# A change to a kernel

A Trainium2 kernel in raw Bass. Each change is traced through the code before it is run; then its result is given, and at the end why.

## The inputs

From the reference program:

~~~python
D_MODEL = 1024
BATCH = 1
SEQ = 256
DEPTH = 2
CHUNK = 64
N_A = DEPTH // 2
N_B = DEPTH - N_A
N_DENSE = (DEPTH + 1) // 2
N_MOE = DEPTH // 2
GMLP_CHUNK = 128
A_FFN = 6 * D_MODEL
A_HALF = A_FFN // 2
A_GROUPS = 8
A_GROUP_DIM = A_HALF // A_GROUPS
B_HEAD_DIM = 64
B_HEADS = D_MODEL // B_HEAD_DIM
Q_BLOCK = 128
D_FF = ((8 * D_MODEL // 3 + 255) // 256) * 256
N_EXPERTS = 8
TOP_K = 2
D_EXPERT = 7 * D_MODEL // 2
RMS_EPS = 1e-6
NEG_INF = -1e30
HEAD_DIM = 64
ROT_DIM = HEAD_DIM // 4
ROPE_THETA = 500000.0
DIL_GROUPS = ((128, 1), (512, 4), (2048, 16))
HEADS_PER_DIL_GROUP = 2
N_HEADS_A = len(DIL_GROUPS) * HEADS_PER_DIL_GROUP
N_HEADS_B = 6
N_HEADS_M = 4
MOBA_BLOCK = 256
MOBA_TOPK = 3
MOBA_Q_CHUNK = 32
N_MEM = 256
D_FF_2 = 4 * D_MODEL
N_BRANCH = 3
WIDTH_A = N_HEADS_A * HEAD_DIM
WIDTH_A_OUT = HEADS_PER_DIL_GROUP * HEAD_DIM
WIDTH_B = N_HEADS_B * HEAD_DIM
WIDTH_M = N_HEADS_M * HEAD_DIM
D_IN = 3 * WIDTH_A + 3 * WIDTH_B + WIDTH_M + N_BRANCH * D_MODEL
def setup_inputs(seed=0):
    out = dict(first_inputs(seed))
    for name, value in second_inputs(seed + 1).items():
        if name != "x":
            out[name + "_2"] = value
    return out
def setup_inputs(seed=0):
    import zlib
    import numpy as np
    out = dict(_drawn_inputs(seed))
    spreads = {}
    factors = {'a_v_norm_g': 3.173,
     'kv_norm_g': 8.0,
     'kv_b_f': 3.658,
     'k_norm_g': 3.925,
     'b_norm_g': 4.478,
     'q_norm_g': 8.0,
     'norm_mix_2': 3.945,
     'norm_mem_2': 8.0}
    for name, (base, spread) in spreads.items():
        noise = np.random.default_rng([zlib.crc32(name.encode()), seed]).standard_normal(out[name].shape)
        drawn = base * np.exp(spread * noise) if base else spread * noise
        out[name] = jnp.asarray(drawn.astype(out[name].dtype))
    for name, factor in factors.items():
        out[name] = (out[name] * factor).astype(out[name].dtype)
    return out
~~~

## The kernel

This version passes the check below. Parts that the changes do not touch are left out, as marked.

~~~python
from contextlib import ExitStack
import concourse.bass as bass
from concourse import mybir
F32 = mybir.dt.float32
F32R = mybir.dt.float32r
BF16 = mybir.dt.bfloat16
I32 = mybir.dt.int32
U32 = mybir.dt.uint32
ALU = mybir.AluOpType
ACT = mybir.ActivationFunctionType
AX = mybir.AxisListType
P = 128
S = 256
NT = S // P
D = 1024
KC = D // P
BANK = 512
EPS = 1e-6
DEPTH = 2
HD = 64
# ... lines 21 to 26 left out
HEADS = D // HD
N_EXP = 8
# ... lines 29 to 33 left out
W_A, W_B, W_M = 384, 384, 256
# ... lines 35 to 44 left out
C_ID, C_TRI, C_IOTA, C_ONES, C_COS = 0, 128, 256, 384, 640
# ... lines 46 to 50 left out
G_K, G_Q, G_BF, G_L = 48, 49, 50, 51
N_SML = G_L + DEPTH * 3 * KC
GATES = [0, 1, 4, 5, 2, 3]
QKVG = [("kv", 0), ("kv", 1), ("bi", 0), ("bi", 1), ("kv", 2), ("kv", 3), ("bi", 2), ("bi", 3)]
# ... lines 55 to 99 left out
T_NUM, T_BANK, T_PREV = {}, {}, {}
def number_fills():
    last = [None, None]
    for where, keys in (("first", T_FIRST), ("layer", T_LAYER)):
        if where == "layer":
            last = [None, None]
        for n, k in enumerate(keys):
            bank = k[-1] % 2
# ... lines 108 to 126 left out
def expert_units():
    keys = []
# ... lines 129 to 147 left out
def items_layer():
    out = []
    for t in range(NT):
        a = []
        for hh in range(H_A):
            tiles = []
            for g, (diag, off) in enumerate(((CAUSAL, NEAR), (D4, D4OFF), (D16, D16OFF))):
                head = 2 * g + hh
# ... lines 156 to 158 left out
             for h in range(H_B)]
        m = [(H_A + h, [(12 + h, 6 + h // 2, kt, ("m", h), None, None) for kt in range(NT)])
             for h in range(H_M)]
        if t == 0:
            out += [(t, a), (t, b)]
        else:
            out += [(t, a[0:1]), (t, a[1:2]), (t, b[0:3]), (t, b[3:6])]
# ... lines 166 to 173 stand in the diff
            w_layer, out):
    ctx = ExitStack()
    with ctx:
        def sb(name, shape, dt=F32):
            return ctx.enter_context(nc.sbuf_tensor(name, shape, dt))
        def sem(name):
            return ctx.enter_context(nc.semaphore(name))
        raw = sb("raw", [P, RING, UNIT])
# ... lines 182 to 185 left out
        x_hi = sb("x_hi", [P, KC, S], F32R)
        x_lo = sb("x_lo", [P, KC, S], F32R)
        t_hi = sb("t_hi", [P, KC, S], F32R)
        t_lo = sb("t_lo", [P, KC, S], F32R)
        gu = sb("gu", [P, NT, BANK])
        pr = sb("pr", [P, NT, BANK])
        arena = sb("arena", [P, 6 * NT * D])
        qz = sb("qz", [P, HEADS, S])
        kT = sb("kT", [P, KC, S])
        cst = sb("cst", [P, N_CST])
# ... lines 196 to 204 stand in the diff
        rs = sb("rs", [P, 2 * HEADS])
        rsn = sb("rsn", [P, len(LATE), NT])
        ssv = sb("ssv", [P, NT, NA])
        nmx = sb("nmx", [P, 2, 8])
        sums = sb("sums", [P, NT, HEADS])
        rsum = sb("rsum", [P, NT, HEADS])
        npass_i = sb("npass_i", [P, 1], I32)
        ident = cst[:, C_ID:C_ID + P]
# ... lines 213 to 215 left out
        ones = cst[:, C_ONES:C_ONES + P]
        ones2 = cst[:, C_ONES:C_ONES + S]
        mask_f = gu[:, :, :].rearrange("p t n -> p (t n)")[:, 0:N_MASK * P]
        def slab(n, width=NT * D, at=0):
            return arena[:, n * NT * D + at:n * NT * D + at + width]
        v_a = slab(0, NT * A_HALF).rearrange("p (t n) -> p t n", t=NT)
        gv_b = slab(3, A_HALF)
        wsT = slab(4, A_GROUPS * P, at=D).rearrange("p (g i) -> p g i", g=A_GROUPS)
        ws = slab(5, A_GROUPS * P).rearrange("p (g j) -> p g j", g=A_GROUPS)
        wsr = slab(5).rearrange("p (t g i) -> p t g i", t=NT, g=A_GROUPS)
        k_t = slab(0).rearrange("p (t n) -> p t n", t=NT)
        v_t = slab(1).rearrange("p (t n) -> p t n", t=NT)
# ... lines 228 to 238 stand in the diff
        dispg = slab(0, NT * SLOTS, at=D + 256).rearrange("p (t n) -> p t n", t=NT)
        comb = slab(0, S, at=D + 512)
        ye = slab(1, D)
        lg = slab(1, NT * 8, at=D).rearrange("p (t n) -> p t n", t=NT)
        mx8 = slab(1, NT * 8, at=D + 16).rearrange("p (t n) -> p t n", t=NT)
        mi8 = slab(1, NT * 8, at=D + 32).bitcast(U32).rearrange("p (t n) -> p t n", t=NT)
        mif = slab(1, NT * 8, at=D + 48).rearrange("p (t n) -> p t n", t=NT)
# ... lines 246 to 259 left out
        Y = ctx.enter_context(nc.psum_tensor("Y", [P, 4, BANK], F32))
        U = ctx.enter_context(nc.psum_tensor("U", [P, 2, BANK], F32))
        T = ctx.enter_context(nc.psum_tensor("T", [P, 2, BANK], F32))
# ... lines 263 to 266 left out
        def pair(n):
            return [U[:, t, :] for t in range(NT)] if n % 2 == 0 else [Y[:, t, :] for t in range(NT)]
        side = [Y[:, NT + t, :] for t in range(NT)]
# ... lines 270 to 279 left out
        s_rest = sem("s_rest")
# ... lines 281 to 284 left out
        s_wf = sem("s_wf")
        s_wr = sem("s_wr")
# ... lines 287 to 289 left out
        s_zero = sem("s_zero")
        s_bf = sem("s_bf")
# ... lines 292 to 295 left out
        t_filled = sem("t_filled")
        t_split = sem("t_split")
        t_done = sem("t_done")
# ... lines 299 to 303 left out
        proj_out = sem("proj_out")
        hid_act = sem("hid_act")
        hid_ready = sem("hid_ready")
        v_ready = sem("v_ready")
        sp_v = sem("sp_v")
        sp_a = sem("sp_a")
        h_done = sem("h_done")
        v_step = sem("v_step")
        f_diag = sem("f_diag")
# ... lines 313 to 318 stand in the diff
        p_turned = sem("p_turned")
        pT_a = sem("pT_a")
        pT_v = sem("pT_v")
        pv_done = sem("pv_done")
        gate_tile0 = sem("gate_tile0")
        bi_tile0 = sem("bi_tile0")
        o0_turned = sem("o0_turned")
# ... lines 326 to 330 left out
        r_wr = sem("r_wr")
# ... lines 332 to 361 left out
        def filled(key, l=None):
            n = T_NUM[key] + 1
            return n if l is None else l * N_TL + n
# ... lines 365 to 367 left out
        def proj(key, l=None):
            n = PROJ[key] + 1
            return n if l is None else l * N_PL + n
# ... lines 371 to 376 left out
        def xr_no(key, l=None):
            n = XRS[key] + 1
            return n if l is None else l * 2 + n
        def rs_no(key, l=None):
            n = LATE[key] + 1
            return n if l is None else l * 3 + n
        def h_no(stage, t, l=None):
            n = H_STAGE[stage] * NT + t + 1
            return n if l is None else l * (2 * NT) + n
# ... lines 386 to 391 stand in the diff
            return rsn[:, LATE[key], t:t + 1]
        def sums_no(key, l=None):
            n = ["ad", "fd", "bo", "wo", "md"].index(key) + 1
            return n if l is None else l * 2 + n
        def item_no(i, l=None):
            return i + 1 if l is None else l * N_I2 + N_I1 + i + 1
        def pj_no(br, t, l):
# ... lines 399 to 409 left out
        def _(sp):
            sp.dma_start(ident, cst_d[:, C_ID:C_ID + P]).then_inc(s_const, 16)
            sp.dma_start(h[:, 0, :], x[0, 0:P, :]).then_inc(s_x[0], 16)
            sp.dma_start(sml[:, :], sml_d).then_inc(s_const, 16)
            for u in range(N_FIRST):
                if u == 1:
                    sp.dma_start(h[:, 1, :], x[0, P:S, :]).then_inc(s_x[1], 16)
# ... lines 417 to 442 left out
                sp.wait_ge(xr_ready, xr_no("M") + DEPTH * 2 + t + 1)
                sp.dma_start(out[0, t * P:(t + 1) * P, :], xr[:, t, :]).then_inc(s_out, 16)
            sp.wait_ge(s_out, NT * 16)
        @block.gpsimd
        def _(pool):
            pool.wait_ge(loaded[1], 16)
            pool.dma_start(gv_b, gv_d.partition_broadcast(P)).then_inc(s_gv, 16)
# ... lines 450 to 457 stand in the diff
            pool.wait_ge(o_done, o_no(1, DEPTH - 1))
            pool.dma_start(gfin, gfin_d.partition_broadcast(P)).then_inc(s_gfin, 16)
        @block.scalar
        def _(act):
            at = [0]
            def hi(u, l=None):
                s = unit_slot(u)
                n = LANDED[u]
                act.wait_ge(loaded[s], n if l is None else l * (N_LAYER // RING * 16) + n)
                if u >= RING:
                    n = u + 1 - RING
                    act.wait_ge(unit_used, n if l is None else l * N_LAYER + n)
                act.activation(w_hi[:, s, :], raw[:, s, :], ACT.Copy).then_inc(hi_ready, 1)
            def ahead(key, l=None):
                end = N_FIRST if l is None else N_FIRST + N_LAYER
                while at[0] < min(UNITS[key] + AHEAD + 1, end):
                    hi(at[0], l)
                    at[0] += 1
# ... lines 476 to 480 left out
            def split_rows(name, dest, gain, l=None, groups=4, start=0):
                for g in range(start, groups):
                    act.wait_ge(t_filled, filled((name, g), l))
# ... lines 484 to 487 left out
                    else:
                        for i in range(4):
                            last = act.activation(dest[:, k0 + i, tok], T[:, b, i * P:(i + 1) * P], ACT.Copy,
                                                  scale=gain[:, k0 + i:k0 + i + 1])
# ... lines 492 to 500 left out
            def evac(key, dest, func, banks, norm, l=None):
# ... lines 502 to 505 left out
                last.then_inc(proj_out, 1)
# ... lines 507 to 529 left out
            def split_hidden(key, chunks, l=None):
                buf = key[1] % 2
                for b in range(chunks // 2):
                    k = (*key, b) if chunks == 4 else key
                    act.wait_ge(t_filled, filled(k, l))
                    d = t_hi[:, 4 * buf + 2 * b:4 * buf + 2 * b + 2, :]
                    act.activation(d.rearrange("p k n -> p (k n)"), T[:, T_BANK[k], :], ACT.Copy).then_inc(t_split, 1)
            def split_o0(dest, chunks, l=None):
                act.wait_ge(o0_turned, 1 if l is None else l + 2)
                for g in range(2):
                    k = slice(4 * g, min(4 * g + 4, chunks))
                    n = k.stop - k.start
                    act.activation(dest[:, k, 0:P], Y[:, g, 0:n * P].rearrange("p (k n) -> p k n", k=n),
                                   ACT.Copy).then_inc(o0_hi, 1)
            def softmax(items, beside, l=None):
                beside(-1)
                for i in range(-1, len(items)):
# ... lines 547 to 554 left out
                    act.wait_ge(mx_ready, item_no(i + 1, l))
# ... lines 556 to 562 left out
            def pT_copy(i, l):
                act.wait_ge(p_turned, item_no(i, l))
                act.activation(pT_sb[:, 0:BANK], U[:, 0, :], ACT.Copy).then_inc(pT_a, 1)
# ... lines 566 to 577 left out
            def spatial():
                for j in range(1, NT * A_GROUPS, 2):
                    t, g = j // A_GROUPS, j % A_GROUPS
                    act.wait_ge(t_filled, filled(("sp", j)))
                    act.activation(v_a[:, t, g * A_GD:(g + 1) * A_GD], T[:, T_BANK["sp", j], 0:A_GD], ACT.Identity,
                                   bias=sml[:, G_BT + g:G_BT + g + 1]).then_inc(sp_a, 1)
# ... lines 584 to 589 left out
            root("KV", NT)
            def evac_part(key, banks):
                name, c = key
                dest = {"kv": (k_t, v_t), "bi": (q_t, gate_t)}[name][c // 2]
                evac(key, lambda t: dest[:, t, c % 2 * BANK:(c % 2 + 1) * BANK],
                     ACT.Sigmoid if name == "bi" and c >= 2 else ACT.Copy, banks, "KV")
            evac_part(QKVG[0], pair(0))
            split_rows("nB", t_hi, gains(G_B), groups=2)
# ... lines 598 to 618 stand in the diff
                                   scale=late("KV", 0)).then_inc(gate_tile0, 1)
                if AHEAD1[i + 1]:
                    ahead(AHEAD1[i + 1])
            softmax(ITEMS1, beside1)
            ahead(("bi", 3, 1))
            act.wait_ge(unit_used, used(("bi", 3, 1)))
            act.activation(gate_t[:, 1, BANK:2 * BANK], side[1], ACT.Sigmoid, scale=late("KV", 1)).then_inc(proj_out, 1)
            split_rows("oT", x_hi, None, start=2)
# ... lines 627 to 629 left out
            act.activation(gw[:, :, 1:2], gw[:, :, 0:1], ACT.Exp).then_inc(r_exp, 1)
            act.wait_ge(unit_used, N_FIRST)
            act.sem_inc(e_used, RING)
            def gather_hi(e, b, n):
                act.wait_ge(e_gath, n)
                act.activation(x_hi[:, 4 * b:4 * b + 4, tokens(e)], Y[:, 3 - b, :].rearrange("p (k n) -> p k n", k=4),
                               ACT.Copy).then_inc(e_ghi, 1)
# ... lines 637 to 641 left out
            with act.Fori(0, npass) as ps:
# ... lines 643 to 647 left out
                def e_hi_next():
# ... lines 649 to 652 left out
                    act.activation(w_hi[:, s, :], e_raw(k), ACT.Copy).then_inc(e_hi, 1)
# ... lines 654 to 663 left out
                for g in range(N_STEP):
# ... lines 665 to 677 left out
                    act.activation(t_hi[:, 4 * (g % 2):4 * (g % 2) + 4, 0:SLOTS],
                                   T[:, g % 2, :].rearrange("p (k n) -> p k n", k=4), ACT.Copy).then_inc(e_thi, 1)
# ... lines 680 to 687 left out
            for l in range(DEPTH):
# ... lines 689 to 709 left out
                def ahead_gate(b):
                    key, hf = gate_unit(b)
# ... lines 712 to 738 left out
        def _(dve):
            at = [0]
            steps = [0]
            def order(ins):
                steps[0] += 1
                ins.then_inc(v_step, 1)
                dve.wait_ge(v_step, steps[0])
# ... lines 746 to 749 left out
            def ahead(key, l=None):
                end = N_FIRST if l is None else N_FIRST + N_LAYER
                while at[0] < min(UNITS[key] + AHEAD + 1, end):
                    lo(at[0], l)
                    at[0] += 1
# ... lines 755 to 797 left out
            def gated(key, other, l=None):
                if key != ("au", 0):
                    ahead((*key, 1), l)
                if key[1] > 0:
                    before = (key[0], key[1] - 1)
# ... lines 803 to 822 left out
            def split_hidden(key, chunks, l=None):
                buf = key[1] % 2
                for b in range(chunks // 2):
# ... lines 826 to 828 left out
                    dve.tensor_tensor(t_lo[:, sl, :].rearrange("p k n -> p (k n)"), T[:, T_BANK[k], :],
                                      t_hi[:, sl, :].rearrange("p k n -> p (k n)").bitcast(F32),
                                      ALU.subtract).then_inc(t_done, 1)
# ... lines 832 to 848 left out
            def softmax(items, beside, finish, l=None):
                for i in range(-1, len(items)):
                    if i >= 0:
                        n = sum(len(o[1]) for o in items[i][1]) * P
                        dve.wait_ge(p_turned, item_no(i, l))
                        dve.tensor_copy(pT_sb[:, BANK:n], U[:, 1, 0:n - BANK]).then_inc(pT_v, 1)
                    if i + 1 < len(items):
                        outs = items[i + 1][1]
                        w = len(outs[0][1]) * P
                        dve.wait_ge(l_filled, item_no(i + 1, l))
# ... lines 859 to 864 left out
                    if i >= 0 and (i + 1 == len(items) or items[i + 1][0] != items[i][0]):
                        dve.wait_ge(pv_done, item_no(i, l))
# ... lines 867 to 883 left out
            for c in range(NA):
                ahead(("av", c, 1))
                if c == 3:
                    for i in range(2):
                        dve.wait_ge(t_filled, filled(("wsT", i)))
                        dve.tensor_copy(wsT[:, 4 * i:4 * i + 4, :].rearrange("p g n -> p (g n)"),
                                        T[:, T_BANK["wsT", i], :]).then_inc(t_done, 1)
                    dve.wait_ge(t_done, filled(("wsT", 1)))
                    dve.memset(wsT[HD:P, :, 0:HD], 0.0)
                dve.wait_ge(proj_out, proj(("av", c)))
# ... lines 894 to 904 left out
            dve.tensor_copy(identb[:, :], ident).then_inc(s_bf, 1)
            dve.tensor_copy(maskb[:, :, :].rearrange("p m n -> p (m n)"), mask_f).then_inc(s_bf, 1)
            dve.wait_ge(s_bf, 2)
            dve.wait_ge(s_rest, 16)
            order(dve.tensor_reduce(ss[:, :], ssv[:, :, :], AX.X, ALU.add))
            dve.tensor_scalar(var[:, 0:NT], ss[:, :], 1.0 / A_HALF, EPS, ALU.mult, ALU.add).then_inc(n_var, 1)
            inverse(NT, "V")
            for t in range(NT):
                dve.tensor_scalar(wsr[:, t, :, :].rearrange("p g i -> p (g i)"), wsT[:, :, :].rearrange("p g i -> p (g i)"),
                                  rs[:, t:t + 1], None, ALU.mult).then_inc(v_ready, 1)
            ahead(("au", 0, 1))
            for j in range(0, NT * A_GROUPS, 2):
                t, g = j // A_GROUPS, j % A_GROUPS
                dve.wait_ge(t_filled, filled(("sp", j)))
                dve.tensor_scalar(v_a[:, t, g * A_GD:(g + 1) * A_GD], T[:, T_BANK["sp", j], 0:A_GD],
                                  sml[:, G_BT + g:G_BT + g + 1], None, ALU.add).then_inc(sp_v, 1)
            dve.wait_ge(sp_v, A_GROUPS * NT // 2)
            dve.wait_ge(sp_a, A_GROUPS * NT // 2)
            dve.sem_inc(t_done, NT * A_GROUPS)
# ... lines 924 to 926 left out
            row_scale(h, "F")
            dve.wait_ge(rs_ready, rs_no("F"))
            mlp("fu", "fd", NF, 2, 1, None)
            add_and_split(("fd", NF - 2), ("fd", NF - 1), ("kv", 0, 0), "nKV", gains(G_KV))
            after_h("F")
            row_scale(h, "KV")
            dve.wait_ge(rs_ready, rs_no("KV"))
# ... lines 934 to 944 stand in the diff
                    last = dve.tensor_reduce(var[:, t * HEADS:(t + 1) * HEADS],
                                             sq_t[:, t, :].rearrange("p (o d) -> p o d", d=HD), AX.X, ALU.add)
                order(last)
                dve.tensor_scalar(var[:, :], var[:, :], 1.0 / HD, EPS, ALU.mult, ALU.add).then_inc(n_var, 1)
                ahead(after)
                inverse(2 * HEADS, key)
                for t in range(NT):
                    r3 = rows[:, t, :].rearrange("p (o d) -> p o d", d=HD)
                    last = dve.tensor_tensor(r3, r3, rs[:, t * HEADS:(t + 1) * HEADS].unsqueeze(2).to_broadcast([P, HEADS, HD]),
                                             ALU.mult)
                last.then_inc(v_ready, 1)
            ahead(("kv", 0, 1))
            split_rows("nB", t_hi, t_lo, gains(G_B), groups=2)
# ... lines 958 to 969 stand in the diff
            dve.wait_ge(t_done, filled(("fT", 0)))
# ... lines 971 to 996 stand in the diff
            def finish1(t):
                over_sums(t, HEADS).then_inc(o_done, 1)
            def beside1(i):
                if AHEAD1[i + 1]:
                    ahead(AHEAD1[i + 1])
                if i == N_I1 - 2:
                    dve.wait_ge(o_done, o_no(0))
                    dve.wait_ge(proj_out, proj(("bi", 2)))
# ... lines 1005 to 1008 left out
            dve.wait_ge(proj_out, proj(("bi", 3)))
# ... lines 1010 to 1032 left out
            dve.tensor_tensor(gw[:, :, 0:1], mx8[:, :, 1:2], mx8[:, :, 0:1], ALU.subtract).then_inc(r_diff, 1)
# ... lines 1034 to 1066 left out
            def gather_lo(e, b, n):
                dve.wait_ge(e_ghi, n)
                dve.tensor_tensor(x_lo[:, 4 * b:4 * b + 4, tokens(e)], Y[:, 3 - b, :].rearrange("p (k n) -> p k n", k=4),
                                  x_hi[:, 4 * b:4 * b + 4, tokens(e)].bitcast(F32), ALU.subtract).then_inc(e_glo, 1)
# ... lines 1071 to 1075 left out
            with dve.Fori(0, npass) as ps:
# ... lines 1077 to 1083 left out
                def e_lo_next():
# ... lines 1085 to 1087 left out
                    dve.tensor_tensor(w_lo[:, s, :], e_raw(k), w_hi[:, s, :].bitcast(F32), ALU.subtract).then_inc(e_lo, 1)
# ... lines 1089 to 1096 left out
                for g in range(N_STEP):
# ... lines 1098 to 1100 left out
                    dve.tensor_tensor(pr[:, 0, :], gu[:, 0, :], U[:, 1, :], ALU.mult).then_inc(e_hid, 1)
# ... lines 1102 to 1105 left out
                    dve.tensor_tensor(t_lo[:, sl, 0:SLOTS], T[:, g % 2, :].rearrange("p (k n) -> p k n", k=4),
                                      t_hi[:, sl, 0:SLOTS].bitcast(F32), ALU.subtract).then_inc(e_tlo, 1)
# ... lines 1108 to 1110 left out
                    if s == 3:
                        dve.wait_ge(e_turn, n0 + (e + 1))
                        dve.tensor_copy(comb, Y[:, 2, 0:S]).then_inc(e_comb, 1)
# ... lines 1114 to 1120 left out
            for l in range(DEPTH):
# ... lines 1122 to 1127 left out
                if l == 0:
                    dve.wait_ge(e_scat, npass * (N_EXP * E_SCAT) + E_SCAT // 2)
# ... lines 1130 to 1132 left out
                if l == 0:
                    dve.wait_ge(e_scat, npass * (N_EXP * E_SCAT) + E_SCAT)
# ... lines 1135 to 1148 left out
                dve.wait_ge(proj_out, proj(("in", NQ - 1), l))
                for t in range(NT):
# ... lines 1151 to 1157 left out
                        last = dve.tensor_tensor(rot[:, f], a, b, ALU.mult)
                    order(last)
                    dve.tensor_tensor(x1, rot[:, 0], rot[:, 1], ALU.subtract)
                    last = dve.tensor_tensor(x2, rot[:, 2], rot[:, 3], ALU.add)
                    if t == 0:
                        order(last)
                last.then_inc(v_ready, 1)
                def ahead_gate(b):
# ... lines 1166 to 1171 stand in the diff
                        r = slice(half * HD, (half + 1) * HD)
                        last = dve.tensor_scalar(qz[r, 4 * g + half:4 * g + 4:2, :],
                                                 T[r, T_BANK["qT2", g], :].rearrange("p (k n) -> p k n", k=2),
                                                 HD ** -0.5, None, ALU.mult)
                    last.then_inc(t_done, 1)
                ahead_gate(1)
                for g in range(4):
                    dve.wait_ge(t_filled, filled(("kT2", g), l))
                    dve.tensor_copy(kT[:, 2 * g:2 * g + 2, :].rearrange("p k n -> p (k n)"),
                                    T[:, T_BANK["kT2", g], :]).then_inc(t_done, 1)
# ... lines 1182 to 1185 left out
                for g, n in ((2, 4), (3, 2)):
                    dve.wait_ge(t_split, split(("oT2", g), l))
                    k = slice(4 * (g - 2), 4 * (g - 2) + n)
                    dve.tensor_tensor(t_lo[:, k, P:S], T[:, g % 2, 0:n * P].rearrange("p (k n) -> p k n", k=n),
                                      t_hi[:, k, P:S].bitcast(F32), ALU.subtract).then_inc(t_done, 1)
# ... lines 1191 to 1208 left out
                dve.wait_ge(proj_out, proj(("in", NQ + GATES[-1]), l))
# ... lines 1210 to 1228 left out
            for t in range(NT):
# ... lines 1230 to 1236 left out
                dve.tensor_scalar(var[:, one], ss[:, one], 1.0 / D, EPS, ALU.mult, ALU.add).then_inc(n_var, 1)
# ... lines 1238 to 1241 left out
                dve.scalar_tensor_tensor(xr[:, t, :], h[:, t, :], rs[:, one], gfin, ALU.mult, ALU.mult).then_inc(xr_ready, 1)
        @block.tensor
        def _(pe):
# ... lines 1245 to 1248 left out
            def up_unit(key, hf, banks, a_hi, a_lo, l=None):
                pe.wait_ge(lo_ready, used((*key, hf), l))
                for t in range(NT):
                    last = up_tile(key, hf, t, banks, a_hi, a_lo)
                last.then_inc(unit_used, 1)
            def up_moved(key, banks, name, rows, ready, l=None):
                for t, hf in ((0, 0), (0, 1), (1, 0), (1, 1)):
# ... lines 1256 to 1258 left out
                    pe.wait_ge(lo_ready, used((*key, hf), l))
                    pe.wait_ge(t_done, filled((name, 2 * t + hf), l))
# ... lines 1261 to 1268 left out
            def up_tile(key, hf, t, banks, a_hi, a_lo):
                s = unit_slot(UNITS[(*key, hf)])
                for q in range(4):
                    kc = 4 * hf + q
# ... lines 1273 to 1280 left out
            def beside_unit(key, hf, first, a_hi, a_lo, l=None):
                if hf == 0 and not first:
                    pe.wait_ge(proj_out, proj(key, l) - 1)
                up_unit(key, hf, side, a_hi, a_lo, l)
# ... lines 1285 to 1320 left out
            def out_moved(key, turned, rows, ready, between, l=None, beside_first=False):
                part = lambda i: (x_hi[:, 2 * i:2 * i + 2, :], x_lo[:, 2 * i:2 * i + 2, :])
                for t, i in ((0, 0), (0, 1), (1, 0), (1, 1)):
# ... lines 1324 to 1328 left out
                    if t == 1 or not beside_first:
                        pe.wait_ge(t_done, filled((turned, 2 * t), l))
# ... lines 1331 to 1333 left out
                pe.wait_ge(t_done, filled((turned, 3), l))
                down_last_two([(key, 2), (key, 3)], [part(2), part(3)], between, l)
            def fill(key, l=None):
                prev = T_PREV[key]
                if prev is not None:
                    pe.wait_ge(t_done, filled(prev, l))
                return T[:, T_BANK[key], :]
            def turn_rows(name, rows, l=None, groups=4, start=0):
                for g in range(start, groups):
                    bank = fill((name, g), l)
# ... lines 1344 to 1347 left out
                    last.then_inc(t_filled, 1)
            def turn_hidden(key, chunks, l=None):
                pe.wait_ge(hid_ready, hid(key, l))
                for b in range(chunks // 2):
                    k = (*key, b) if chunks == 4 else key
                    bank = fill(k, l)
# ... lines 1354 to 1357 left out
                    last.then_inc(t_filled, 1)
            def project(key, n, a_hi, a_lo, l=None):
                if n >= 2:
                    pe.wait_ge(proj_out, proj(key, l) - 2)
                up(key, pair(n), a_hi, a_lo, l)
            def mlp(name, dname, n_chunks, chunks, per, between, l=None, moved=None):
                def downs(c, units):
                    last_fill = (name, c, chunks // 2 - 1) if chunks == 4 else (name, c)
                    pe.wait_ge(t_done, filled(last_fill, l))
# ... lines 1367 to 1389 left out
                pe.wait_ge(t_done, filled((name, c, 1) if chunks == 4 else (name, c), l))
# ... lines 1391 to 1393 left out
            def spatial():
                for j in range(NT * A_GROUPS):
                    t, g = j // A_GROUPS, j % A_GROUPS
                    pe.wait_ge(v_ready, t + 1)
                    if j < 2:
                        bank = fill(("sp", j))
                    else:
                        pe.wait_ge((sp_v, sp_a)[j % 2], j // 2)
                        bank = T[:, T_BANK["sp", j], :]
                    pe.matmul(bank[:, 0:A_GD], wsr[:, t, g, :], v_a[:, t, g * A_GD:(g + 1) * A_GD], start=True, stop=True)\
                        .then_inc(t_filled, 1)
            def turn_o0(chunks, l=None):
                pe.wait_ge(*((xr_ready, xr_no("O0")) if l is None else (o_done, o_no(0, l))))
# ... lines 1407 to 1409 left out
            def softmax(items, value, beside, l=None):
                def logits(i):
                    if i >= 1:
                        pe.wait_ge(p_ready, item_no(i - 1, l))
                    c = 0
                    for o, tiles in items[i][1]:
                        for head, kp, kt, v, mask, forget in tiles:
# ... lines 1417 to 1425 stand in the diff
                    last.then_inc(l_filled, 1)
                logits(0)
                beside(-1)
                for i in range(len(items)):
                    t, outs = items[i]
                    pe.wait_ge(p_ready, item_no(i, l))
                    n = sum(len(tiles) for _, tiles in outs)
# ... lines 1433 to 1440 left out
                    pe.wait_ge(pT_a, item_no(i, l))
                    pe.wait_ge(pT_v, item_no(i, l))
# ... lines 1443 to 1460 left out
            for c in range(NA):
# ... lines 1462 to 1465 left out
                if c == 2:
                    pe.wait_ge(s_wsp, 16)
                    for i in range(2):
                        bank = fill(("wsT", i))
                        for q in range(4):
                            last = pe.transpose(bank[:, q * P:(q + 1) * P], ws[:, 4 * i + q, :], ident)
                        last.then_inc(t_filled, 1)
# ... lines 1473 to 1522 stand in the diff
                    u, t = n // NT, n % NT
                    beside_half(("bi", 2 + u // 2), u % 2, t, t_hi, t_lo, signal=bi_tile0 if n == 6 else None)
            softmax(ITEMS1, lambda tile: v_t[:, tile[2], tile[3][1] * HD:(tile[3][1] + 1) * HD], beside1)
            pe.wait_ge(o0_done, o0_no())
            o_tile = lambda t: pe.wait_ge(xr_ready, xr_no("O"))
            out_moved("bo", "oT", xr, o_tile, lambda: turn_first("nM", h, h_tile("B")), beside_first=True)
            pe.wait_ge(r_wr, 1)
            for t in range(NT):
# ... lines 1531 to 1533 left out
                pe.wait_ge(t_done, filled(("nM", 2 * t + 1)))
# ... lines 1535 to 1544 left out
            pe.matmul(U[:, 0, 32:32 + N_EXP], ones, chosen[:, 1, :], start=False, stop=True).then_inc(r_place, 1)
            pe.wait_ge(xr_ready, xr_no("M"))
            def gather(b, disp_no):
                pe.wait_ge(e_disp, disp_no)
                for q in range(4):
                    kc = 4 * b + q
# ... lines 1551 to 1559 left out
            with pe.Fori(0, npass) as ps:
# ... lines 1561 to 1568 left out
                def e_up(g):
# ... lines 1570 to 1574 left out
                    for j in range(4):
# ... lines 1576 to 1578 left out
                        for q in range(4):
                            kc = 4 * (j % 2) + q
# ... lines 1581 to 1636 left out
            for l in range(DEPTH):
# ... lines 1638 to 1649 left out
                def gates(b):
                    key, hf = gate_unit(b)
                    beside_unit(key, hf, b == 0, x_hi, x_lo, l)
                def gates_half(n):
                    key, hf = gate_unit(n // NT)
# ... lines 1655 to 1664 left out
                for name, cols in (("qT2", q_at), ("kT2", k_at)):
                    for g in range(4):
                        bank = fill((name, g), l)
                        for i in range(2):
                            rows, c = cols[2 * g + i]
# ... lines 1670 to 1674 left out
                def value(tile):
                    which, head = tile[3]
                    rows, c = {"a": (qkv, a0 + 2 * W_A), "b": (qkv, b0 + 2 * W_B), "m": (km, W_M)}[which]
# ... lines 1678 to 1681 left out
                for g, n in ((2, 4), (3, 2)):
                    bank = fill(("oT2", g), l)
# ... lines 1684 to 1739 left out
def laid_out(np, a):
    def cols(w, width=BANK):
        return w.reshape(2, 4, P, -1, width).transpose(3, 0, 2, 1, 4).reshape(-1, 2, P, 4 * width)
    def rows(w):
# ... lines 1744 to 1761 left out
    for l in range(DEPTH):
        proj = np.concatenate([a["w_proj_a_2"][l], a["w_proj_m_2"][l], a["w_proj_b_2"][l]], axis=0)
# ... lines 1764 to 1768 left out
def kernel(**inputs):
# ... lines 1770 to 1774 left out
    sml = np.zeros((P, N_SML), f32)
# ... lines 1776 to 1778 left out
    sml[:, G_K] = np.tile(a["k_norm_g"], 2)
    sml[:, G_Q] = np.tile(a["q_norm_g"][0], 2)
# ... lines 1781 to 1799 left out
~~~

## The check

Each version is built for the chip and then run in the instruction-level simulator with its race detector on. The run must end, and the outputs must be finite and agree with the reference within bounds. A version can fail by a data race, a semaphore race, a deadlock, NaN or inf, wrong values, a read of memory that it has not written, or a refusal by the build. The simulator fills memory that was never written with NaN and refuses most reads of bytes that still belong to an earlier tile.

## Change 1, to the kernel above

~~~diff
--- before.py
+++ after.py
@@ -166,8 +166,8 @@
         out.append((t, m))
     return out
 ITEMS1, ITEMS2 = items_first(), items_layer()
-BESIDE1 = [[0], [1], [2], [3], [4, 6], [5], [7]]
-AHEAD1 = [("bi", 2, 0), ("bi", 2, 0), ("bi", 2, 1), ("bi", 2, 1), ("bi", 3, 0), None, None]
+BESIDE1 = [[0, 1], [2], [3], [4], [6], [5], [7]]
+AHEAD1 = [("bi", 2, 0), ("bi", 2, 1), ("bi", 2, 1), ("bi", 2, 1), ("bi", 3, 0), None, None]
 BESIDE2 = [[6, 7], [8, 9], [10, 11], [12, 13], [14, 15], [16, 17], [18, 19], [20], [21]]
 N_I1, N_I2 = len(ITEMS1), len(ITEMS2)
 def program(nc, x, mem, cst_d, masks_d, sml_d, gv_d, gm_d, gfin_d, a_w_spatial, kv_f, m_w_router, w_first, w_expert,
@@ -196,9 +196,8 @@
         sml = sb("sml", [P, N_SML])
         identb = sb("identb", [P, P], BF16)
         maskb = sb("maskb", [P, N_MASK, P], BF16)
-        wf = sb("wf", [P, KC, HEADS])
-        wr = sb("wr", [P, KC, N_EXP])
-        wr2 = sb("wr2", [P, KC, 2 * N_EXP], F32R)
+        wf2 = sb("wf2", [P, KC, 2 * HEADS], F32R)
+        wr2 = wf2[:, :, 0:2 * N_EXP]
         ss = sb("ss", [P, NT])
         var = sb("var", [P, 2 * HEADS])
         sd = sb("sd", [P, 2 * HEADS])
@@ -228,11 +227,11 @@
         q_t = slab(2).rearrange("p (t n) -> p t n", t=NT)
         gate_t = slab(3).rearrange("p (t n) -> p t n", t=NT)
         sq_t = slab(4).rearrange("p (t n) -> p t n", t=NT)
-        sel = slab(5).rearrange("p (h j) -> p h j", h=HEADS)
-        fz = sq_t[:, 0, 0:S]
-        fa = sq_t[:, 0, S:2 * S]
-        fe = sq_t[:, 0, 2 * S:3 * S]
-        ncum = sq_t[:, 1, 0:S]
+        k_more = slab(5).rearrange("p (h n) -> p h n", h=KC)
+        fz, fa, fe, ncum = [qz[:, i, :] for i in range(4)]
+        wf = kT[:, 0, 0:KC * HEADS].rearrange("p (k n) -> p k n", k=KC)
+        wr = kT[:, 1, 0:KC * N_EXP].rearrange("p (k n) -> p k n", k=KC)
+        gq = slab(3, 1)
         diag = pr[:, :, 0:P]
         gm_b = slab(0, D)
         disp = slab(0, NT * SLOTS, at=D).rearrange("p (t n) -> p t n", t=NT)
@@ -313,6 +312,9 @@
         f_z = sem("f_z")
         f_e = sem("f_e")
         ncum_ready = sem("ncum_ready")
+        s_ncum = sem("s_ncum")
+        f_wf = sem("f_wf")
+        odd_done = sem("odd_done")
         l_filled = sem("l_filled")
         mx_ready = sem("mx_ready")
         p_ready = sem("p_ready")
@@ -386,6 +388,17 @@
         def layer_gain(l, j):
             at = G_L + (l * 3 + j) * KC
             return sml[:, at:at + KC]
+        def keys_of(head):
+            return kT[:, head, :] if head < KC else k_more[:, head - KC, :]
+        def four_keys(g, half):
+            part = kT if g < 2 else k_more
+            return part[0:HD, 4 * (g % 2) + half:4 * (g % 2) + 4:2, :]
+        def four_queries(g, half):
+            return qz[0:HD, 4 * g + half:4 * g + 4:2, :]
+        def turned_heads(name, g, half):
+            return T[half * HD:(half + 1) * HD, T_BANK[name, g], :].rearrange("p (k n) -> p k n", k=2)
+        def odd_no(name, g):
+            return (0 if name == "kT" else 4) + g + 1
         def token_tile(g):
             return g // 2, 4 * (g % 2), slice(g // 2 * P, (g // 2 + 1) * P)
         def late(key, t):
@@ -450,8 +463,13 @@
             pool.dma_start(ws, a_w_spatial[0].rearrange("g i j -> i g j")).then_inc(s_wsp, 16)
             pool.dma_start(mask_f, masks_d).then_inc(s_mask, 16)
             pool.dma_start(cst[:, P:N_CST], cst_d[:, P:N_CST]).then_inc(s_rest, 16)
-            pool.dma_start(wf[:, :, :], kv_f.rearrange("(kc p) n -> p kc n", p=P)).then_inc(s_wf, 16)
-            pool.dma_start(wr[:, :, :], m_w_router[0].rearrange("(kc p) n -> p kc n", p=P)).then_inc(s_wr, 16)
+            pool.dma_start(wf, kv_f.rearrange("(kc p) n -> p kc n", p=P)).then_inc(s_wf, 16)
+            pool.dma_start(wr, m_w_router[0].rearrange("(kc p) n -> p kc n", p=P)).then_inc(s_wr, 16)
+            pool.memset(qz[HD:HD + 1, :, :], 1.0).then_inc(s_zero, 1)
+            pool.wait_ge(ncum_ready, 1)
+            pool.dma_start(kT[HD:HD + 1, :, :], ncum[0:KC, :]).then_inc(s_ncum, 16)
+            pool.dma_start(k_more[HD:HD + 1, :, :], ncum[KC:HEADS, :]).then_inc(s_ncum, 16)
+            pool.wait_ge(l_filled, item_no(N_I1 - 1))
             pool.memset(qz[:, :, :], 0.0).then_inc(s_zero, 1)
             pool.wait_ge(xr_ready, xr_no("O"))
             pool.dma_start(gm_b, gm_d.partition_broadcast(P)).then_inc(s_gm, 16)
@@ -598,21 +616,35 @@
             ahead(("kv", 1, 0))
             split_rows("nB", t_hi, gains(G_B), start=2)
             evac_part(QKVG[1], pair(1))
+            act.wait_ge(f_z, 1)
+            act.activation(fe[0:HEADS, :], fa[0:HEADS, :], ACT.Exp).then_inc(f_e, 1)
             ahead(("bi", 0, 0))
+            act.wait_ge(f_z, 2)
+            act.activation(fe[0:HEADS, :], fa[0:HEADS, :], ACT.Ln).then_inc(f_e, 1)
             root("K", 2 * HEADS)
-            for n in range(2, 4):
-                evac_part(QKVG[n], pair(n))
+            evac_part(QKVG[2], pair(2))
+            def odd_heads(name, dest, g, gain):
+                act.wait_ge(t_filled, filled((name, g)))
+                act.activation(dest(g, 1), turned_heads(name, g, 1), ACT.Copy, scale=gain[HD:P, :]).then_inc(odd_done, 1)
+            g_k = sml[:, G_K:G_K + 1]
+            ahead(("bi", 1, 0))
+            for g in range(2):
+                odd_heads("kT", four_keys, g, g_k)
+            evac_part(QKVG[3], pair(3))
+            for g in range(2, 4):
+                odd_heads("kT", four_keys, g, g_k)
             ahead(("kv", 2, 0))
             root("Q", 2 * HEADS)
-            ahead(("kv", 2, 1))
-            act.wait_ge(f_z, 1)
-            act.activation(fe[0:HEADS, :], fa[0:HEADS, :], ACT.Exp).then_inc(f_e, 1)
             evac_part(("kv", 2), side)
-            act.wait_ge(f_z, 2)
-            act.activation(fe[0:HEADS, :], fa[0:HEADS, :], ACT.Ln).then_inc(f_e, 1)
+            act.wait_ge(s_ncum, 32)
+            for g in range(2):
+                odd_heads("qT", four_queries, g, gq)
+            ahead(("kv", 3, 0))
+            for g in range(2, 4):
+                odd_heads("qT", four_queries, g, gq)
             def beside1(i):
-                if i in (-1, 3):
-                    evac_part(QKVG[{-1: 5, 3: 6}[i]], side)
+                if i in (-1, 2):
+                    evac_part(*{-1: (QKVG[5], pair(0)), 2: (QKVG[6], side)}[i])
                 if i == 4:
                     act.wait_ge(bi_tile0, 1)
                     act.activation(gate_t[:, 0, BANK:2 * BANK], side[0], ACT.Sigmoid,
@@ -934,11 +966,11 @@
             for t in range(NT):
                 last = dve.tensor_scalar(diag[:, t, :], ident, late("KV", t), None, ALU.mult)
             last.then_inc(f_diag, 1)
-            dve.tensor_copy(sel, ident[:, 0:HEADS].unsqueeze(2).to_broadcast([P, HEADS, P]))
-            dve.wait_ge(s_wr, 16)
-            order(dve.tensor_copy(wr2[:, :, 0:N_EXP], wr[:, :, :]))
-            dve.tensor_tensor(wr2[:, :, N_EXP:2 * N_EXP], wr[:, :, :], wr2[:, :, 0:N_EXP].bitcast(F32),
-                              ALU.subtract).then_inc(r_wr, 1)
+            dve.tensor_scalar(gq[:, :], sml[:, G_Q:G_Q + 1], HD ** -0.5, None, ALU.mult)
+            dve.wait_ge(s_wf, 16)
+            order(dve.tensor_copy(wf2[:, :, 0:HEADS], wf))
+            dve.tensor_tensor(wf2[:, :, HEADS:2 * HEADS], wf, wf2[:, :, 0:HEADS].bitcast(F32),
+                              ALU.subtract).then_inc(f_wf, 1)
             def head_norm(rows, key, after):
                 for t in range(NT):
                     order(dve.tensor_tensor(sq_t[:, t, :], rows[:, t, :], rows[:, t, :], ALU.mult))
@@ -958,12 +990,6 @@
             ahead(("kv", 1, 0))
             split_rows("nB", t_hi, t_lo, gains(G_B), start=2)
             ahead(("kv", 1, 1))
-            dve.wait_ge(proj_out, proj(("kv", 1)))
-            head_norm(k_t, "K", ("bi", 0, 0))
-            ahead(("bi", 1, 1))
-            dve.wait_ge(proj_out, proj(("bi", 1)))
-            head_norm(q_t, "Q", ("kv", 2, 0))
-            order(dve.memset(sq_t[:, :, :], 0.0))
             dve.wait_ge(t_filled, filled(("fT", 0)))
             order(dve.tensor_copy(fe[0:HEADS, :], T[0:HEADS, 0, S:2 * S]))
             dve.tensor_tensor(fz[0:HEADS, :], T[0:HEADS, 0, 0:S], fe[0:HEADS, :], ALU.mult).then_inc(t_done, 1)
@@ -971,26 +997,36 @@
             order(dve.tensor_scalar(fz[0:HEADS, :], fz[0:HEADS, :], sml[0:HEADS, G_BF:G_BF + 1], None, ALU.add))
             order(dve.tensor_scalar(fe[0:HEADS, :], fz[0:HEADS, :], -1.0, None, ALU.mult))
             dve.tensor_tensor(fa[0:HEADS, :], fe[0:HEADS, :], fz[0:HEADS, :], ALU.min).then_inc(f_z, 1)
-            ahead(("kv", 2, 1))
+            dve.wait_ge(s_wr, 16)
+            order(dve.tensor_copy(wr2[:, :, 0:N_EXP], wr))
+            dve.tensor_tensor(wr2[:, :, N_EXP:2 * N_EXP], wr, wr2[:, :, 0:N_EXP].bitcast(F32),
+                              ALU.subtract).then_inc(r_wr, 1)
             dve.wait_ge(f_e, 1)
             dve.tensor_scalar(fa[0:HEADS, :], fe[0:HEADS, :], 1.0, None, ALU.add).then_inc(f_z, 1)
-            for g in range(4):
-                dve.wait_ge(t_filled, filled(("kT", g)))
-                dve.tensor_scalar(kT[:, 2 * g:2 * g + 2, :].rearrange("p k n -> p (k n)"), T[:, T_BANK["kT", g], :],
-                                  sml[:, G_K:G_K + 1], None, ALU.mult).then_inc(t_done, 1)
+            dve.wait_ge(proj_out, proj(("kv", 1)))
+            head_norm(k_t, "K", ("bi", 0, 0))
             dve.wait_ge(f_e, 2)
             order(dve.scalar_tensor_tensor(fa[0:HEADS, :], fz[0:HEADS, :], 0.0, fe[0:HEADS, :], ALU.min, ALU.subtract))
             dve.tensor_tensor_scan(ncum[0:HEADS, :], ones2[0:HEADS, :], fa[0:HEADS, :], 0.0, ALU.mult, ALU.subtract).then_inc(ncum_ready, 1)
+            def even_heads(name, dest, g, gain):
+                dve.wait_ge(t_filled, filled((name, g)))
+                dve.tensor_scalar(dest(g, 0), turned_heads(name, g, 0), gain[0:HD, :], None, ALU.mult).then_inc(t_done, 1)
+            g_k = sml[:, G_K:G_K + 1]
+            ahead(("bi", 1, 0))
+            for g in range(2):
+                even_heads("kT", four_keys, g, g_k)
+            ahead(("bi", 1, 1))
+            for g in range(2, 4):
+                even_heads("kT", four_keys, g, g_k)
+            dve.wait_ge(proj_out, proj(("bi", 1)))
+            head_norm(q_t, "Q", ("kv", 2, 0))
+            ahead(("kv", 2, 1))
+            dve.wait_ge(s_ncum, 32)
+            for g in range(2):
+                even_heads("qT", four_queries, g, gq)
             ahead(("kv", 3, 0))
-            dve.wait_ge(s_zero, 1)
-            for g in range(4):
-                dve.wait_ge(t_filled, filled(("qT", g)))
-                for half in range(2):
-                    r = slice(half * HD, (half + 1) * HD)
-                    last = dve.tensor_scalar(qz[r, 4 * g + half:4 * g + 4:2, :],
-                                             T[r, T_BANK["qT", g], :].rearrange("p (k n) -> p k n", k=2),
-                                             sml[r, G_Q:G_Q + 1], HD ** -0.5, ALU.mult, ALU.mult)
-                last.then_inc(t_done, 1)
+            for g in range(2, 4):
+                even_heads("qT", four_queries, g, gq)
             ahead(("kv", 3, 1))
             def output_gate(t):
                 dve.tensor_tensor(xr[:, t, :], xr[:, t, :], gate_t[:, t, :], ALU.mult).then_inc(xr_ready, 1)
@@ -1166,6 +1202,7 @@
                     key, hf = gate_unit(b)
                     ahead((*key, hf), l)
                 ahead_gate(0)
+                dve.wait_ge(s_zero, 2)
                 for g in range(4):
                     dve.wait_ge(t_filled, filled(("qT2", g), l))
                     for half in range(2):
@@ -1417,9 +1454,11 @@
                             dst = logit_bank[:, c:c + P]
                             q = qz[:, head, items[i][0] * P:(items[i][0] + 1) * P]
                             keys = slice(kt * P, (kt + 1) * P)
-                            last = pe.matmul(dst, q, kT[:, kp, keys], start=True, stop=forget is None and mask is None)
-                            if forget is not None:
-                                last = pe.matmul(dst, sel[:, forget, :], ncum[:, keys], start=False, stop=mask is None)
+                            if forget is None:
+                                last = pe.matmul(dst, q, kT[:, kp, keys], start=True, stop=mask is None)
+                            else:
+                                r = slice(0, HD + 1)
+                                last = pe.matmul(dst, q[r, :], keys_of(forget)[r, keys], start=True, stop=mask is None)
                             if mask is not None:
                                 last = pe.matmul(dst, identb[:, :], maskb[:, mask, :], start=False, stop=True)
                             c += P
@@ -1473,50 +1512,60 @@
             pe.wait_ge(proj_out, proj(("av", NA - 1)))
             mlp("au", "ad", NA, 4, 2, lambda: turn_first("nF", h, h_tile("A")))
             mlp("fu", "fd", NF, 2, 1, lambda: turn_first("nKV", h, h_tile("F")), moved=("nF", h, h_tile("A")))
+            def forget_rows():
+                pe.wait_ge(f_wf, 1)
+                bank = fill(("fT", 0))
+                for kc in range(KC):
+                    w_f = [wf2[:, kc, n * HEADS:(n + 1) * HEADS] for n in range(2)]
+                    for n, (w, part) in enumerate(((w_f[0], x_hi), (w_f[0], x_lo), (w_f[1], x_hi))):
+                        last = pe.matmul(bank[0:HEADS, 0:S], w, part[:, kc, :],
+                                         start=n == 0 and kc == 0, stop=n == 2 and kc == KC - 1)
+                pe.wait_ge(f_diag, 1)
+                pe.wait_ge(s_rest, 16)
+                for t in range(NT):
+                    last = pe.matmul(bank[0:HEADS, S + t * P:S + (t + 1) * P], ones[:, 0:HEADS], diag[:, t, :], start=True, stop=True)
+                last.then_inc(t_filled, 1)
+            def turn_heads(name, rows, groups):
+                for g in groups:
+                    before = odd_no(name, g) - 2
+                    if before > 0:
+                        pe.wait_ge(odd_done, before)
+                    bank = fill((name, g))
+                    for i in range(2):
+                        for t in range(NT):
+                            c = (2 * g + i) * P
+                            last = pe.transpose(bank[:, i * S + t * P:i * S + (t + 1) * P], rows[:, t, c:c + P], ident)
+                    last.then_inc(t_filled, 1)
             for n in range(4):
                 if n == 0:
                     up_moved(QKVG[0], pair(0), "nKV", h, h_tile("F"))
                 else:
                     if n == 2:
                         pe.wait_ge(t_done, filled(("nB", 3)))
+                        forget_rows()
                     if n >= 2:
                         pe.wait_ge(proj_out, proj(QKVG[n]) - 2)
                     for hf in range(2):
                         up_unit(QKVG[n], hf, pair(n), *((x_hi, x_lo) if QKVG[n][0] == "kv" else (t_hi, t_lo)))
                         if n == 1 and hf == 0:
                             turn_rows("nB", h, start=2)
+                        if n == 3 and hf == 0:
+                            pe.wait_ge(v_ready, NT + 1)
+                            turn_heads("kT", k_t, range(2))
                 if n == 0:
                     turn_rows("nB", h, groups=2)
-            pe.wait_ge(s_wf, 16)
-            bank = fill(("fT", 0))
-            for n, part in enumerate((x_hi, x_lo)):
-                for kc in range(KC):
-                    last = pe.matmul(bank[0:HEADS, 0:S], wf[:, kc, :], part[:, kc, :].bitcast(F32),
-                                     start=n == 0 and kc == 0, stop=n == 1 and kc == KC - 1)
-            pe.wait_ge(f_diag, 1)
-            pe.wait_ge(s_rest, 16)
-            for t in range(NT):
-                last = pe.matmul(bank[0:HEADS, S + t * P:S + (t + 1) * P], ones[:, 0:HEADS], diag[:, t, :], start=True, stop=True)
-            last.then_inc(t_filled, 1)
-            def turn_heads(name, rows):
-                for g in range(4):
-                    bank = fill((name, g))
-                    for i in range(2):
-                        for t in range(NT):
-                            c = (2 * g + i) * P
-                            last = pe.transpose(bank[:, i * S + t * P:i * S + (t + 1) * P], rows[:, t, c:c + P], ident)
-                    last.then_inc(t_filled, 1)
+            turn_heads("kT", k_t, range(2, 4))
             for hf in range(2):
                 beside_unit(("kv", 2), hf, True, x_hi, x_lo)
-            pe.wait_ge(v_ready, NT + 1)
-            turn_heads("kT", k_t)
-            beside_unit(("kv", 3), 0, False, x_hi, x_lo)
             pe.wait_ge(v_ready, NT + 2)
-            turn_heads("qT", q_t)
-            beside_unit(("kv", 3), 1, False, x_hi, x_lo)
+            turn_heads("qT", q_t, range(2))
+            pe.wait_ge(proj_out, proj(("bi", 1)))
+            up_unit(("kv", 3), 0, pair(0), x_hi, x_lo)
+            turn_heads("qT", q_t, range(2, 4))
+            up_unit(("kv", 3), 1, pair(0), x_hi, x_lo)
             pe.wait_ge(t_done, filled(("qT", 3)))
-            pe.wait_ge(proj_out, proj(("bi", 1)))
-            pe.wait_ge(ncum_ready, 1)
+            pe.wait_ge(odd_done, odd_no("qT", 3))
+            pe.wait_ge(s_ncum, 32)
             pe.wait_ge(s_bf, 2)
             def beside1(i):
                 for n in BESIDE1[i + 1]:
~~~

### Trace

**Step 1. The hunks.**
- BESIDE1 and AHEAD1 shift the side projections one item earlier.
- `wf2` [128, 8, 32] F32R replaces `wf`, `wr` and the separate `wr2`, which becomes a view of it.
- `fz, fa, fe, ncum` move to `qz[:, 0..3, :]`. `wf` and `wr` move into `kT[:, 0]` and `kT[:, 1]`. `k_more` takes slab 5, and `gq` is column 0 of slab 3.
- New semaphores are `s_ncum`, `f_wf` and `odd_done`. New helpers split heads by parity.
- Pool writes a row of ones to qz partition 64, copies ncum into row 64 of the keys, and zeroes `qz` later.
- ScalarE turns odd heads and VectorE even ones; both engines' order changes.
- Layer code waits `s_zero` at 2.
- The forget logit becomes row 65 of a K=65 matmul.
- TensorE gets `forget_rows`, earlier kT turns, and kv3 in `pair(0)`.

**Step 2. Head indexing.** Chunk 2g+i of a turn holds head 4g+2i on partitions 0–63 and 4g+2i+1 on 64–127. For g=0, half=1, `four_keys` gives kT indices 1, 3. For g=3, half=0 it gives k_more 4, 6, which are heads 12, 14. `keys_of(12)` is `k_more[:, 4, :]`, which agrees. `four_queries(3, 1)` gives 13, 15. Row 64 receives `ncum[0:8]` in kT and `ncum[8:16]` in k_more, so head h meets ncum[h]. With ones in q's row, the product adds ncum[h, key], as the `sel` matmul did. `gq` carries both the gain and HD^-0.5, so the values agree.

**Step 3. T banks and counts.** Fill order stays nB, fT, kT, qT, so the T numbers need no change. For kT g=2, `before` = 1; for qT g=0 it is 3 (kT 2); for qT g=3 it is 6 (qT 1). Each is the odd read of the bank's previous contents, while `fill` covers the even read. After qT, TensorE waits `odd_done` at 8. Could ScalarE and VectorE collide while reading one bank together? They read partitions 64–127 and 0–63. The Trainium skill's PSUM page says different quadrants of one bank may be accessed at once, and these are different quadrants.

**Step 4. `wf`, `wr`, `wf2`.** The DMAs fill kT; VectorE waits `s_wf` 16 and `s_wr` 16 before reading. Does `wr2` overwrite `wf2` too soon? VectorE writes it after `t_filled` for fT, which follows all of `forget_rows`' matmuls. Row 64 of kT is overwritten after `ncum_ready`, later in VectorE's stream than both reads. ScalarE's first kT write follows the `v_ready` NT+1 that TensorE waited on, after the same reads.

`forget_rows` sums hi·hi, hi·lo and lo·hi, both operands F32R, with start on the first and stop on the last. The diag groups come after it, so clearing the bank's bits harms no open sum.

**Step 5. Scratch in `qz`.** fz to ncum use partitions 0–15, and the ones memset uses 64, so there is no overlap. Query writes to 0–63 wait `s_ncum` 32 on both engines, after the scan and after the copies read ncum. ScalarE's Ln read of `fa` is covered by `f_e` 2 before VectorE rewrites it. The removed sq_t memset served the 128-row `sel` matmul, now gone.

**Step 6. `gq` in slab 3.** `gate_t` shares the column. bi2 is its first writer, by `evac_part` at i=2. Those units follow TensorE's waits on `t_done` for qT 3 and on `odd_done` 8, hence every read of gq. ScalarE's read is ordered after its write through `ncum_ready` and `s_ncum`.

**Step 7. The ones row.** Who waits for the first memset? The old `s_zero` 1 wait is removed; the only wait left is for 2. TensorE reads row 64 after `s_ncum` 32, whose DMAs Pool issues after the memset and after `ncum_ready`. The GPSIMD page says Pool instructions in a row are no barrier between Q7 cores, so this chain rests on Pool's queue order rather than a completion wait. By that page, partition 64 belongs to core 4, while cores 0 and 1 write descriptors. The memset is 4096 elements, issued before the whole wait for ncum. Formally this order is thinner than the others; it stays open as a risk.

**Step 8. The later zeroing.** It waits `l_filled` N_I1, so all of the first part's logits have read qz. The layer's query writes wait `s_zero` 2. This closes for the logits' reads and the layer's query writes.

**Step 9. Deadlock.** The old ScalarE code ran `ahead(("bi", 0, 0))` and then evacuated bi0 and bi1. ScalarE waits `f_z` 1 after kv1's evacuation; `forget_rows` runs before bi0 and needs only `f_wf`, `f_diag`, `s_rest` and nB 3. VectorE gives `f_z` 2 before `head_norm`, so Ln and root K follow.

In the kT turns, VectorE's `ahead(("bi", 1, 1))` may need a hi that ScalarE makes after odd kT 0, 1. Those need only `t_filled` for kT 0, 1, already reached. The qT case is alike: odd 0 and 1 need kT's evens, then `ahead(("kv", 3, 0))` releases VectorE. No cycle appears in the printed lines; the `evac` and `root` bodies are left out.

**Step 10. kv3 in `pair(0)`.** U was freed by bi0's evacuation; TensorE waits for bi1's, which comes later. ScalarE drains U in `beside1(-1)`, before the first softmax item; the unseen lines hold its `p_ready`. Side projections: n=0..3 now end at i=1, the bi2 evacuation moves to i=2 where n=4 sits, and n=6 remains at 3 before `bi_tile0` at i=4. `AHEAD1` names `("bi", 2, 1)` at i=0, where n=2 uses it.

**Step 11. Operand legality.** ScalarE reads T at 64 and writes at 0, with the gain taken at 64; starts are quadrant aligned. The K=65 operands both start at 0. The ncum copy goes from [8, 256] to [1, 8, 256], equal at 2048 elements and stepping partitions only in dim 0. Whether the builder accepts unequal ranks is not shown.

**Step 12. Weighing.** No certain fault was found. The riskiest access is the read of qz row 64, closed only by `pe.wait_ge(s_ncum, 32)` through Pool's order; a data race there is the main alternative, and the ncum copy's shape comes second. The forecast is a pass.

Verdict before the run: it passes the check (chance of passing: 66 in 100).

### Result

The version failed with a data race.

~~~text
RaceCondition: Single-core race (core 0)
READ(qz) without proper synchronization with prior op WRITE(qz) which is Pool instruction #11, but this READ is only synchronized with Pool instructions through #4.
Prior Instruction I-1873 :  PL Memset out=[dt.float32@qz_set+262144:[[4096, 1], [1, 4096]]] mode=Const constant=1065353216  update:S[s_zero]++1
Current Instruction I-11734 :  PE Matmult wait:S[s_bf]>=2 out=[dt.float32@Y_set:[[2048, 128], [1, 128]]] in=[dt.float32@kT_set:[[2048, 65], [1, 128]], dt.float32@qz_set:[[4096, 65], [1, 128]]] start_tensor_calc=True stop_tensor_calc=False tile_size=(128, 128) tile_position=(0, 0) 
~~~

## Trying a fix

Step 7 found this fault: PE Matmult I-11734 reads qz row 64, written by Memset I-1873, Pool instruction #11, while TensorE is synchronized only through #4. The memset's `s_zero` increment has no waiter before the logits; `s_ncum` 32 does not prove its completion.

~~~diff
--- before.py
+++ after.py
@@ -1567,4 +1567,5 @@
             pe.wait_ge(odd_done, odd_no("qT", 3))
             pe.wait_ge(s_ncum, 32)
+            pe.wait_ge(s_zero, 1)
             pe.wait_ge(s_bf, 2)
             def beside1(i):
~~~

TensorE now sees the ones row complete before its first logit. The second `s_zero` increment follows Pool's wait on `l_filled`, which these logits supply, so it comes after the new wait and cannot race with it. The same chain puts the zeroing after the first memset. The first memset waits for no logit, so no cycle arises. A later fault in the reordered projections or layer code remains possible. Chance of passing: 85 in 100.

The patched version passed the check.

The pass confirms that the wait orders the memset before TensorE's reads of the ones row, and that no second fault showed; the patched version was not run on a chip. The patch cures the fault and undoes no line of the change. It gives up only a start of the logits before the memset ends. The printed lines show no other place to mend, since the layer's query writes already wait for `s_zero` 2.

## Why change 1 failed

The GPSIMD page of the Trainium skill ties an instruction's completion to what waits on its own semaphore. A count raised by DMAs issued later on the same queue does not report a memset that Pool had not waited for or drained before issuing them, so here a reader of the memset's bytes needs a wait on `s_zero`, its own or one earlier in the chain of waits that leads to it, or an explicit drain on Pool before those DMAs.

Before the change, VectorE's `dve.wait_ge(s_zero, 1)` stood ahead of its writes to `qz`, and TensorE waited `t_done` for `qT` 3.

Harm on a chip is unclear: the memset is issued before Pool's wait for `ncum_ready`, so it has probably landed.

The trace in hindsight. Steps 7 and 12 went wrong. Step 7 found the pair, noted that "The old `s_zero` 1 wait is removed; the only wait left is for 2", and left it open as a risk. Step 12 then called the read "closed only by `pe.wait_ge(s_ncum, 32)` through Pool's order". That took issue order on Pool for completion of the memset. Nothing between the memset and the first logits waits on `s_zero` in the printed lines, which made the race a finding to forecast rather than an alternative to a pass.

Step 7 also gave partition 64 to core 4. Cores are counted from the operand's start partition, so a memset that starts at 64 puts it on core 0. The counts recomputed in steps 3, 8 and 10 hold, and the patched version passes with them unchanged.

To carry over. When a change removes a wait on a memset's semaphore and adds a new reader, look for a wait on that same semaphore on the way to the reader. The completion of a DMA issued later on the Pool queue does not report the memset's completion, unless Pool had waited for or drained the memset before issuing the DMA.
